# A change to a kernel

A Trainium2 kernel in raw Bass. Each change is traced through the code before it is run; then its result is given, and at the end why.

## The inputs

From the reference program:

~~~python
D_MODEL = 1024
BATCH = 1
SEQ = 512
DEPTH = 1
D_MIX = D_MODEL
D_A = D_MIX // 2
D_B = D_MIX - D_A
HEAD_DIM = 64
N_GROUPS_A = D_A // HEAD_DIM
N_GROUPS_B = D_B // HEAD_DIM
K_SHORT = 3
K_CONFORMER = 31
K_FFN = 3
D_FF = 2816
D_IN = 3 * D_A + 2 * D_B
RMS_EPS = 1e-6
LN_EPS = 1e-5
DEPTH_2 = 2
CHUNK = 64
N_MIXERS = 2
RET_HEADS = 4
RET_DK = D_MODEL // RET_HEADS
RET_DV = 2 * RET_DK
RET_QK = RET_HEADS * RET_DK
RET_VW = RET_HEADS * RET_DV
ROPE_BASE = 10000.0
ATT_HEADS = 16
ATT_DH = D_MODEL // ATT_HEADS
PAST_CHUNKS = 8
BAND_PAST = PAST_CHUNKS * CHUNK
BAND = (PAST_CHUNKS + 1) * CHUNK
MAX_REL = 256
REL_TABLE = MAX_REL + CHUNK
D_FF_2 = 4 * D_MODEL
EPS = 1e-6
_drawn_inputs = setup_inputs
def setup_inputs(seed=0):
    out = dict(first_inputs(seed))
    for name, value in second_inputs(seed + 1).items():
        if name != "x":
            out[name + "_2"] = value
    return out
def setup_inputs(seed=0):
    import zlib
    import numpy as np
    out = dict(_drawn_inputs(seed))
    spreads = {}
    factors = {'ln_b_b': 4.739,
     'ret_gn_g_2': 13.802,
     'att_rel_bias_2': 64.0,
     'mlp_norm_g_2': 4.615,
     'att_w_in_2': 3.485,
     'att_w_out_2': 3.43}
    for name, (base, spread) in spreads.items():
        noise = np.random.default_rng([zlib.crc32(name.encode()), seed]).standard_normal(out[name].shape)
        drawn = base * np.exp(spread * noise) if base else spread * noise
        out[name] = __import__('jax').numpy.asarray(drawn.astype(out[name].dtype))
    for name, factor in factors.items():
        out[name] = (out[name] * factor).astype(out[name].dtype)
    return out
~~~

## The kernel

This version passes the check below. Parts that the changes do not touch are left out, as marked.

~~~python
from contextlib import ExitStack
import concourse.bass as bass
from concourse import mybir
import numpy as np
F32 = mybir.dt.float32
F32R = mybir.dt.float32r
ALU = mybir.AluOpType
ACT = mybir.ActivationFunctionType
P = 128
SEQ = 512
D = 1024
KT = D // P
ST = SEQ // P
HALF = 128
FF = 2816
D_A = 512
TAPS = 31
PADC = TAPS // 2
UPW = SEQ + 2 * PADC
RET_HEADS = 4
ATT_HEADS = 16
MLP_CHUNKS = 4
EPS = 1e-6
# ... lines 24 to 29 stand in the diff
                  ("norm_ffn_g", 8), ("norm_final_g", 8), ("mix_norm_g_2", 16), ("ret_gn_g_2", 16),
                  ("mlp_norm_g_2", 16), ("final_norm_g_2", 8), ("conv_b_w", 124), ("conv_ffn_w", 66)):
# ... lines 32 to 37 stand in the diff
PACKED = 1280
TURNED = ((4, 0, 512), (5, 512, 512), (6, 1024, 256))
SCORES = {0: (2, 0), 2: (2, 128), 3: (3, 0), 1: (2, 0)}
POOL_OUTS = (2, 5)
K4_ORDER = [0, 2, 1, 3, 4, 6, 5, 7]
NATURAL = list(range(KT))
# ... lines 44 to 50 left out
class Counts:
    def __init__(self, engine, sems):
        self.engine = engine
        self.of = {s: Count() for s in sems}
        self.block, self.unit = Count(), Count()
        self.latest = None
    def made(self, sem, k=1):
        self.of[sem].n += k
        self.latest = sem
        return k
    def next(self, sem, k=1):
        self.of[sem].n += k
        return self.of[sem].value()
    def now(self, sem):
        return self.of[sem].value()
    def own(self):
        return self.latest, self.of[self.latest].value()
    def repeat(self, turns, body):
        every = [*self.of.values(), self.block, self.unit]
        before = [x.n for x in every]
# ... lines 71 to 74 left out
        with self.engine.Fori(1, turns) as i:
            for x, b, p in zip(every, before, per):
                x.n, x.per, x.turn = b, p, i
            body(i)
        for x, b, p in zip(every, before, per):
            assert x.n - b == p
            x.n, x.turn = b + turns * p, None
# ... lines 82 to 87 stand in the diff
            return ctx.enter_context(nc.sbuf_tensor(name, shape, dt))
        x = sb("x", [P, KT, SEQ])
        xh = sb("xh", [P, KT, SEQ], F32R)
        xl = sb("xl", [P, KT, SEQ], F32R)
        hh = sb("hid_hi", [P, KT, SEQ], F32R)
        hl = sb("hid_lo", [P, KT, SEQ], F32R)
        raw = sb("raw", [P, 2, 2048])
        wh = sb("w_hi", [P, 2, 2048], F32R)
        wl = sb("w_lo", [P, 2, 2048], F32R)
        qh = sb("q_hi", [P, 2, SEQ], F32R)
# ... lines 98 to 102 left out
        pth = sb("probs_t_hi", [P, PACKED], F32R)
        ptl = sb("probs_t_lo", [P, PACKED], F32R)
        work = sb("work", [P, 8448])
        r_bc = sb("r_bc", [P, SEQ])
        ssq = sb("ssq", [P, SEQ])
        sq = sb("sq", [P, SEQ])
        ident = sb("ident", [P, P])
# ... lines 110 to 115 stand in the diff
        ms, root, rc, t4 = (cols[:, 4 * k:4 * k + 4] for k in range(4))
        ms2, r1c = cols[:, 16:20], cols[:, 20:24]
        mv = cols[:, 24:32].rearrange("p (i c) -> p i c", c=2)
        mx, nmx, rs, rinv = (cols[:, 32 + 4 * k:36 + 4 * k] for k in range(4))
        bn = cols[:, 48:54]
        def part(at, *shape):
            n = int(np.prod(shape))
            v = work[:, at:at + n]
# ... lines 124 to 129 stand in the diff
        sg, o_sb, ptf = part(3072, 4, SEQ), part(5120, ST, SEQ), part(7168, PACKED)
        squares = part(5124, 4, SEQ)
        bias, probs = part(0, 4, SEQ), part(2048, 2, PACKED)
        def prow(name, r):
            at, n = ROWS[name]
            assert r < n if isinstance(r, int) else True
            if isinstance(r, int):
                return prm[:, at + r:at + r + 1]
            return prm[:, bass.ds(r + at, 1)]
        sems = []
        def sem(name):
            sems.append(ctx.enter_context(nc.semaphore(name)))
            return sems[-1]
# ... lines 143 to 147 left out
        unit_taken = sem("unit_taken")
        x_added = sem("x_added")
        x_ready = sem("x_ready")
        hid_ready = sem("hid_ready")
        hi_made = sem("hi_made")
        curve_made = sem("curve_made")
        to_hi = sem("to_hi")
        to_curve = sem("to_curve")
        stats_in = sem("stats_in")
        stats_done = sem("stats_done")
# ... lines 158 to 165 left out
        dve_step = sem("dve_step")
        x_landed = [sem(f"x_landed{i}") for i in range(X_LOADS)]
# ... lines 168 to 173 left out
        r_ready = sem("r_ready")
        out_dve = sem("out_dve")
# ... lines 176 to 181 stand in the diff
        n_blocks = sum({"mix": 14, "ffn": 34, "ret": 32, "mlp0": 32, "att": 16, "mlp1": 32}[f] for f in phases)
        def next_prep(f):
# ... lines 184 to 186 left out
            return {"ffn": ("norm", "norm_ffn_g", 0), "ret": ("double", "mix_norm_g_2", 0),
# ... lines 188 to 190 left out
        def _(sp):
            c = Counts(sp, sems)
            def load(matrix, k0, nk, c0, width):
                slot = c.block.n % 2
                if c.block.beyond(1):
                    sp.wait_ge(w_lo, 2 * c.block.value(-1))
                dst = raw[:, slot, 0:nk * width].rearrange("p (k c) -> p k c", k=nk)
                rows = slice(k0, k0 + nk) if isinstance(k0, int) else bass.ds(k0, nk)
                wide = slice(c0, c0 + width) if isinstance(c0, int) else bass.ds(c0, width)
# ... lines 200 to 205 stand in the diff
            def outs_k8(matrix, k0, nk=KT):
                for b in range(4):
                    load(matrix, k0, nk, 256 * b, 256)
            for f in phases:
                if f == "mix":
                    for j in range(2):
                        load(w_in, 0, KT, 3 * D_A + 256 * j, 256)
# ... lines 213 to 258 left out
        def _(pool):
# ... lines 260 to 273 left out
        def _(pe):
# ... lines 275 to 282 left out
            def unit8(rhs, nk=KT, order=None, ready=None, fresh=False, slot=None, half=None, ahead=1):
# ... lines 284 to 290 left out
                order = order or list(range(nk))
                for n, k in enumerate(order):
# ... lines 293 to 295 left out
                    mm = product(ps[:, c.unit.n % banks[0], :], a, [t[:, k, :] for t in rhs], n == 0, n == nk - 1)
                mm.then_inc(unit_done, c.made(unit_done))
                c.unit.n += 1
            def unit4(rhs, k0, ready=None, fresh=False, bank0=None):
                slot, half = c.unit.n // 2 % 2, c.unit.n % 2
                pe.wait_ge(w_lo, c.unit.value(1))
                pe.wait_ge(unit_taken, c.unit.value(0 if fresh else -1))
                w = weights(slot, 512)
                for m in range(2):
                    for k in range(4):
                        if ready and m == 0:
                            pe.wait_ge(ready, c.next(ready))
                        f = half + 2 * m
                        a = [t[:, k, P * f:P * (f + 1)] for t in w]
                        bank = (2 * half if bank0 is None else bank0) + m
                        mm = product(ps[:, bank, :], a, [t[:, k0 + k, :] for t in rhs], k == 0, k == 3)
                mm.then_inc(unit_done, c.made(unit_done))
                c.unit.n += 1
            def unit_v(lhs):
# ... lines 315 to 318 left out
                for m in range(2):
                    s = 2 * half + m
                    for k in range(KT):
                        a = [t[:, k, P * s:P * (s + 1)] for t in lhs]
                        mm = product(ps[:, c.unit.n % banks[0], 256 * m:256 * (m + 1)], a, [t[:, k, :] for t in w],
# ... lines 324 to 326 left out
            def column_sums(src, col=0):
                for i in range(ST):
                    mm = nc.tensor.matmul(ps[:, 4, col + i:col + i + 1], src[:, P * i:P * (i + 1)], ones[:, 0:1],
                                          start=True, stop=True, skip_group_check=True)
                return mm
            def stats(second=None):
                pe.wait_ge(stats_in, c.next(stats_in))
                mm = column_sums(ssq)
                if second is not None:
                    mm = column_sums(second, 4)
                mm.then_inc(stats_done, c.made(stats_done))
            def spread():
                pe.wait_ge(stats_in, c.next(stats_in))
                for i in range(ST):
                    mm = nc.tensor.matmul(ps[:, 5, P * i:P * (i + 1)], ones[:, :], diag[:, i, :],
# ... lines 342 to 351 stand in the diff
                            others = 0 if fresh else banks[0] - 1 - n
                            if c.unit.beyond(others):
                                pe.wait_ge(unit_taken, c.unit.value(-others))
                        slot, half = (c.unit.n // 2 + n) % 2 if across else c.unit.n // 2 % 2, 0 if across else n
                        w = weights(slot, 256)
                        for k in part:
                            if n == 0:
                                pe.wait_ge(ready, c.next(ready))
                            a = [t[:, k, HALF * half:HALF * (half + 1)] for t in w]
                            mm = product(ps[:, (c.unit.n + n) % banks[0], :], a, [t[:, k, :] for t in rhs],
                                         k == order[0], k == order[-1])
                        if not first:
# ... lines 364 to 371 stand in the diff
            order = NATURAL
# ... lines 373 to 388 stand in the diff
                    order = K4_ORDER
                if f == "ffn":
                    def chunk(i, tiles=8, first=False):
                        if first:
                            first_units(order)
                        for _ in range(4 if first else 0, 2 * tiles):
                            unit8(X)
# ... lines 396 to 401 left out
                    order = NATURAL
                if f == "ret":
                    def head(h, first=False):
# ... lines 405 to 415 left out
                        for j in range(ST):
                            n = SEQ - P * j
                            for t in range(2):
                                mm = product(ps[:, 4 + j, 0:n], [v[:, t, P * j:P * (j + 1)] for v in (kh, kl)],
# ... lines 420 to 425 left out
                        for i in range(ST):
                            if i >= 2:
                                pe.wait_ge(o_taken, c.next(o_taken))
                            for j in range(i + 1):
                                at = BY_KEY[j] + P * (i - j)
                                mm = product(ps[:, 6 + i % 2, :], [v[:, at:at + P] for v in (pth, ptl)],
# ... lines 432 to 437 left out
                        for j in range(4):
                            for i in range(ST):
                                mm = nc.tensor.transpose(ps[:, 4 + j, P * i:P * (i + 1)],
# ... lines 441 to 448 left out
                    order = K4_ORDER
                if f in ("mlp0", "mlp1"):
# ... lines 451 to 460 left out
                    order = NATURAL
                if f == "att":
# ... lines 463 to 468 left out
                    def scores(h, tiles):
# ... lines 470 to 472 left out
                        for i in tiles:
# ... lines 474 to 479 left out
                            mm = product(ps[:, bank, at:at + n], [v[rows, t, P * i:P * (i + 1)] for v in (qh, ql)],
# ... lines 481 to 483 left out
                    def turn(h):
                        pe.wait_ge(p_ready, c.next(p_ready))
                        for bank, at, n in TURNED:
                            for j in range(ST):
                                if not at <= BY_KEY[j] < at + n:
                                    continue
                                for i in range(j, ST):
                                    src = BY_QUERY[i] + P * j
                                    o = BY_KEY[j] - at + P * (i - j)
                                    mm = nc.tensor.transpose(ps[:, bank, o:o + P], probs[:, h % 2, src:src + P], ident[:, :])
                            mm.then_inc(turned, c.made(turned))
                    def mix(h):
# ... lines 496 to 498 left out
                        for j in range(ST):
                            t = h % 4 // 2
                            n = SEQ - P * j
                            mm = product(ps[:, 7, P * j:SEQ], [v[:, j, P * t:P * (t + 1)] for v in (avh, avl)],
# ... lines 503 to 510 stand in the diff
                    banks[0] = 2
                    unit_v(X)
                    pe.wait_ge(unit_taken, c.unit.n - 1)
                    scores(0, SCORES)
                    unit_v(X)
# ... lines 516 to 546 left out
                    for _ in range(3):
                        unit4(H, 4)
                    order = K4_ORDER
            stats()
            spread()
        @block.scalar
        def _(act):
            c = Counts(act, sems)
# ... lines 555 to 562 stand in the diff
                for _ in range(n):
                    place = c.of[w_hi]
                    halves = place.n
                    if place.turn is None and halves >= 2 * n_blocks:
# ... lines 567 to 571 left out
                    nc.scalar.activation(view[0], view[1], ACT.Copy).then_inc(w_hi, c.made(w_hi))
            def after_unit():
                act.wait_ge(unit_done, c.next(unit_done))
                c.unit.n += 1
                convert()
            def make_root():
                act.wait_ge(to_curve, c.next(to_curve))
                nc.scalar.activation(root, ms, ACT.Sqrt).then_inc(curve_made, c.made(curve_made))
# ... lines 580 to 610 left out
            def value_hi(dst, c0):
                act.wait_ge(unit_done, c.unit.value(1))
                u, half = c.unit.n, c.unit.n % 2
                for m in range(2):
                    s = 2 * half + m
                    last = nc.scalar.activation(dst[:, s, c0:c0 + 256], ps[:, u % banks[0], 256 * m:256 * (m + 1)],
# ... lines 617 to 624 left out
            for d in range(KT):
                act.wait_ge(x_landed[d * X_LOADS // KT], 16)
                nc.scalar.activation(xh[:, d, :], x[:, d, :], ACT.Copy, scale=prow("norm_mix_g", d)).then_inc(
# ... lines 628 to 630 left out
            for d in range(KT):
                nc.scalar.activation(x_squares[:, d, :], x[:, d, :], ACT.Square).then_inc(curve_made, c.made(curve_made))
# ... lines 633 to 636 left out
            act.dma_start(bias_dram, skewed).then_inc(ext_stored, 16)
            for f in phases:
# ... lines 639 to 645 stand in the diff
                            nc.scalar.activation(gbuf[:, t, :], gbuf[:, t, :], ACT.Sigmoid).then_inc(curve_made, c.made(curve_made))
                        if u >= 16:
# ... lines 648 to 656 stand in the diff
                        nc.scalar.activation(cacc[:, t, :], cacc[:, t, :], ACT.Silu, scale=prow("ln_b_g", t),
                                                   bias=prow("ln_b_b", t)).then_inc(act_step, c.made(act_step))
                        act.wait_ge(*c.own())
                        nc.scalar.activation(hh[:, 4 + t, :], cacc[:, t, :], ACT.Copy).then_inc(hi_made, c.made(hi_made))
                    out_units4(nxt)
                if f == "ffn":
                    for dst, src in ((cos, cos_c), (sin, sin_c), (decay, decay_c)) if "ret" in phases else ():
                        act.dma_start(dst, src).then_inc(tab_landed, 16)
# ... lines 665 to 674 left out
                    make_root()
# ... lines 676 to 678 left out
                if f == "ret":
                    def head(h, prepare=None):
# ... lines 681 to 686 stand in the diff
                            act.wait_ge(unit_done, c.next(unit_done))
                            c.unit.n += 1
# ... lines 689 to 692 left out
                        for j in range(ST):
                            act.wait_ge(to_hi, c.next(to_hi))
                            cut = slice(BY_KEY[j], BY_KEY[j] + SEQ - P * j)
                            nc.scalar.activation(pth[:, cut], ptf[:, cut], ACT.Copy).then_inc(hi_made, c.made(hi_made))
                        v_unit(3)
                        def gate(j):
                            taken()
                            nc.scalar.activation(sg[:, j, :], sg[:, j, :], ACT.Silu).then_inc(curve_made, c.made(curve_made))
                            after_unit()
                        gate(0)
                        for i in range(ST):
                            act.wait_ge(mixed_done, c.next(mixed_done))
                            nc.scalar.activation(o_sb[:, i, :], ps[:, 6 + i % 2, :], ACT.Copy).then_inc(curve_made, c.made(curve_made))
                        make_root()
                        gate(1)
                        gate(2)
                        for j in range(3):
                            hi_of(hh[:, j, :], sg[:, j, :])
# ... lines 711 to 717 stand in the diff
                    head(2)
                    head(3, nxt)
# ... lines 720 to 732 left out
                if f == "att":
                    banks[0] = 2
                    make_root()
                    def qk_unit(n):
                        taken()
                        dst = (qh, kh)[n % 2]
# ... lines 739 to 748 left out
                    def exps(h):
                        act.wait_ge(to_curve, c.next(to_curve))
                        for i in range(ST):
                            cut = slice(BY_QUERY[i], BY_QUERY[i] + P * (i + 1))
                            last = nc.scalar.activation(probs[:, h % 2, cut], probs[:, h % 2, cut], ACT.Exp,
# ... lines 754 to 797 left out
        def _(dve):
# ... lines 799 to 803 left out
            def refine(signal=dve_step):
                dve.wait_ge(curve_made, c.next(curve_made))
                V.reciprocal(rc, root).then_inc(dve_step, c.made(dve_step))
                dve.wait_ge(dve_step, c.now(dve_step))
                V.tensor_tensor(t4, rc, rc, ALU.mult).then_inc(dve_step, c.made(dve_step))
                dve.wait_ge(dve_step, c.now(dve_step))
                V.tensor_tensor(t4, t4, ms, ALU.mult).then_inc(dve_step, c.made(dve_step))
                dve.wait_ge(dve_step, c.now(dve_step))
                V.tensor_scalar(t4, t4, -0.5, 1.5, ALU.mult, ALU.add).then_inc(dve_step, c.made(dve_step))
                dve.wait_ge(dve_step, c.now(dve_step))
                V.tensor_tensor(rc, rc, t4, ALU.mult).then_inc(signal, c.made(signal))
                dve.wait_ge(signal, c.now(signal))
            def mean_square(n, eps):
                V.tensor_scalar(ms, ps[:, 4, 0:ST], 1.0 / n, eps, ALU.mult, ALU.add).then_inc(to_curve, c.made(to_curve))
            def diagonals(col, spread=True):
                for i in range(ST):
                    V.tensor_scalar(diag[:, i, :], ident[:, :], col[:, i:i + 1], None, ALU.mult).then_inc(
                        dve_step if i < ST - 1 else stats_in, c.made(dve_step if i < ST - 1 else stats_in))
                if spread:
                    dve.wait_ge(stats_done, c.next(stats_done))
# ... lines 824 to 860 left out
            def out_units8(prepare=None):
                for d in range(KT):
                    dve.wait_ge(unit_done, c.next(unit_done))
                    signal = x_added if prepare else unit_taken
# ... lines 865 to 868 left out
            def out_units4(prepare=None, between=None):
                for n, d in enumerate(K4_ORDER):
# ... lines 871 to 874 left out
                    signal = x_added if prepare else ends
# ... lines 876 to 899 left out
            for d in range(2, KT):
                dve.wait_ge(curve_made, c.next(curve_made))
                dve.wait_ge(dve_step, c.now(dve_step))
                signal = stats_in if d == KT - 1 else dve_step
                V.tensor_tensor(ssq[:, :], ssq[:, :], x_squares[:, d, :], ALU.add).then_inc(signal, c.made(signal))
            dve.wait_ge(*c.own())
# ... lines 906 to 909 left out
            V.memset(upad[:, :, 0:PADC], 0.0).then_inc(dve_step, c.made(dve_step))
            V.memset(upad[:, :, PADC + SEQ:UPW], 0.0).then_inc(dve_step, c.made(dve_step))
            V.memset(apad[:, :, 0:1], 0.0).then_inc(dve_step, c.made(dve_step))
            V.memset(apad[:, :, SEQ + 1:SEQ + 2], 0.0).then_inc(dve_step, c.made(dve_step))
            for f in phases:
# ... lines 915 to 921 stand in the diff
                                k = conv_at[t]
# ... lines 923 to 935 stand in the diff
                        elif c.unit.n >= 8:
                            conv(1, 4)
                    for j in range(2):
                        for t in range(2):
                            scaled(upad[:, 2 * j + t, PADC:PADC + SEQ])
                            if j:
                                conv_step()
                        for t in range(2):
                            scaled(gbuf[:, t, :])
                        for t in range(2):
                            dve.wait_ge(curve_made, c.next(curve_made))
                            u = upad[:, 2 * j + t, PADC:PADC + SEQ]
                            V.tensor_tensor(u, u, gbuf[:, t, :], ALU.mult).then_inc(dve_step, c.made(dve_step))
                            dve.wait_ge(dve_step, c.now(dve_step))
                        if j:
                            conv_step()
                    for t in range(4):
                        scaled(apad[:, t, 1:1 + SEQ])
                        conv_step()
                    for t in range(4):
                        scaled(gbuf[:, t % 2, :])
                        dve.wait_ge(*c.own())
                        a = apad[:, t, 1:1 + SEQ]
                        V.tensor_tensor(a, a, gbuf[:, t % 2, :], ALU.mult).then_inc(dve_step, c.made(dve_step))
                        dve.wait_ge(dve_step, c.now(dve_step))
                        conv_step()
                    dve.wait_ge(ext_stored, 16)
                    for t in range(4):
# ... lines 964 to 967 left out
                        V.tensor_scalar(y, apad[:, t, 0:SEQ], prow("conv_a_w", t), None, ALU.mult).then_inc(dve_step, c.made(dve_step))
                        dve.wait_ge(dve_step, c.now(dve_step))
                        for k in (1, 2):
                            V.scalar_tensor_tensor(y, apad[:, t, k:k + SEQ], prow("conv_a_w", 4 * k + t), y,
                                                           ALU.mult, ALU.add).then_inc(dve_step, c.made(dve_step))
                            dve.wait_ge(dve_step, c.now(dve_step))
                        V.tensor_tensor(y, y, gbuf[:, t % 2, :], ALU.mult).then_inc(to_hi, c.made(to_hi))
                        dve.wait_ge(to_hi, c.now(to_hi))
                        conv_step()
                    hid_lo(3, ybuf[:, 1, :])
# ... lines 978 to 1012 stand in the diff
                                hid_lo(4 + t, tiles[t])
                    out_units4(between=layer_norm)
                    out_units4(nxt)
                if f == "ffn":
                    V.memset(gpad[:, :, 0:1], 0.0).then_inc(dve_step, c.made(dve_step))
                    V.memset(gpad[:, :, SEQ + 1:SEQ + 2], 0.0).then_inc(dve_step, c.made(dve_step))
                    def chunk(i, tiles=8, prepare=None):
                        for b in range(tiles // 2):
# ... lines 1021 to 1032 left out
                            for t in range(2):
                                scaled(hval[:, t, :])
                                dve.wait_ge(*c.own())
                                dve.wait_ge(curve_made, c.next(curve_made))
# ... lines 1037 to 1039 left out
                        hid_lo(tiles - 1, hval[:, 1, :])
                        out_units8(prepare)
                    factor()
                    chunk(0)
                    chunk(1)
# ... lines 1045 to 1063 stand in the diff
                    dve.wait_ge(tab_landed, 48)
                    for t in (cos, sin):
                        V.tensor_tensor(t, t, r_bc[:, :], ALU.mult).then_inc(dve_step, c.made(dve_step))
                    dve.wait_ge(*c.own())
                    def rope(hi, lo, take_r1=False):
                        dve.wait_ge(unit_done, c.next(unit_done))
                        dve.wait_ge(unit_done, c.next(unit_done))
                        a, b = ps[:, c.unit.n % 4, :], ps[:, (c.unit.n + 1) % 4, :]
# ... lines 1072 to 1080 stand in the diff
                            dve.wait_ge(stats_done, c.next(stats_done))
                            V.tensor_copy(ssq[:, :], ps[:, 5, :]).then_inc(dve_step, c.made(dve_step))
                        dve.wait_ge(hi_made, c.next(hi_made))
                        dve.wait_ge(*c.own())
                        V.tensor_tensor(lo[:, :, :], sg[:, 0:2, :], hi[:, :, :].bitcast(F32), ALU.subtract).then_inc(qk_ready, c.made(qk_ready))
                        dve.wait_ge(*c.own())
                    def score_lo(j):
                        cut = slice(BY_KEY[j], BY_KEY[j] + SEQ - P * j)
                        dve.wait_ge(hi_made, c.next(hi_made))
                        V.tensor_tensor(ptl[:, cut], ptf[:, cut], pth[:, cut].bitcast(F32), ALU.subtract).then_inc(
                            pt_ready, c.made(pt_ready))
# ... lines 1092 to 1098 stand in the diff
                        for n in range(3):
                            v_unit(n)
                        for j in range(ST):
# ... lines 1102 to 1106 left out
                            V.tensor_tensor(ptf[:, cut], ps[:, 4 + j, 0:n], dec, ALU.mult).then_inc(to_hi, c.made(to_hi))
                            if j:
                                score_lo(j - 1)
# ... lines 1110 to 1118 stand in the diff
                            V.bn_stats(bn, o_sb[:, i, :]).then_inc(dve_step, c.made(dve_step))
                            dve.wait_ge(dve_step, c.now(dve_step))
                            V.bn_aggr(mv[:, i, :], bn).then_inc(o_taken, c.made(o_taken))
                            dve.wait_ge(o_taken, c.now(o_taken))
                        V.tensor_scalar(ms, mv[:, :, 1], EPS, None, ALU.add).then_inc(to_curve, c.made(to_curve))
                        refine_root()
                        for i in range(ST):
                            V.tensor_scalar(o_sb[:, i, :], o_sb[:, i, :], mv[:, i, 0:1], rc2[:, i:i + 1],
                                                 ALU.subtract, ALU.mult).then_inc(p_ready, c.made(p_ready))
                        scaled(sg[:, 1, :])
                        scaled(sg[:, 2, :])
                        def gated(j):
                            dve.wait_ge(turned, c.next(turned))
                            if j:
                                dve.wait_ge(curve_made, c.next(curve_made))
                            g = prow("ret_gn_g_2", 4 * h + j)
                            V.scalar_tensor_tensor(sg[:, j, :], ps[:, 4 + j, :], g, sg[:, j, :], ALU.mult, ALU.mult).then_inc(to_hi, c.made(to_hi))
                        for j in range(3):
                            gated(j)
                            if j:
                                hid_lo(j - 1, sg[:, j - 1, :])
                        scaled(sg[:, 3, :])
# ... lines 1141 to 1146 stand in the diff
                        dve.wait_ge(curve_made, c.next(curve_made))
                        V.reciprocal(rc2, root).then_inc(dve_step, c.made(dve_step))
                        dve.wait_ge(dve_step, c.now(dve_step))
                        V.tensor_tensor(ms2, rc2, rc2, ALU.mult).then_inc(dve_step, c.made(dve_step))
                        dve.wait_ge(dve_step, c.now(dve_step))
                        V.tensor_tensor(ms2, ms2, ms, ALU.mult).then_inc(dve_step, c.made(dve_step))
                        dve.wait_ge(dve_step, c.now(dve_step))
                        V.tensor_scalar(ms2, ms2, -0.5, 1.5, ALU.mult, ALU.add).then_inc(dve_step, c.made(dve_step))
                        dve.wait_ge(dve_step, c.now(dve_step))
                        V.tensor_tensor(rc2, rc2, ms2, ALU.mult).then_inc(dve_step, c.made(dve_step))
                        dve.wait_ge(dve_step, c.now(dve_step))
                    def value_lo(hi, lo, c0):
# ... lines 1159 to 1161 left out
                        for m in range(2):
                            s = 2 * half + m
                            signal = unit_taken if m else dve_step
# ... lines 1165 to 1190 left out
                if f == "att":
                    banks[0] = 2
                    factor()
                    def value_lo():
# ... lines 1195 to 1197 left out
                        for m in range(2):
                            s = 2 * half + m
                            signal = unit_taken if m else dve_step
# ... lines 1201 to 1223 left out
                    def normalise(h):
# ... lines 1225 to 1227 left out
                        for i in range(ST):
                            cut = slice(BY_QUERY[i], BY_QUERY[i] + P * (i + 1))
                            signal = p_ready if i == ST - 1 else dve_step
# ... lines 1231 to 1241 left out
                    def out_narrow(n):
                        dve.wait_ge(unit_done, c.next(unit_done))
                        for m in range(2):
                            d = K4_ORDER[2 * n + m]
                            signal = unit_taken if m else dve_step
# ... lines 1247 to 1330 left out
~~~

## The check

Each version is built for the chip and then run in the instruction-level simulator with its race detector on. The run must end, and the outputs must be finite and agree with the reference within bounds. A version can fail by a data race, a semaphore race, a deadlock, NaN or inf, wrong values, a read of memory that it has not written, or a refusal by the build. The simulator fills memory that was never written with NaN and refuses most reads of bytes that still belong to an earlier tile.

## Change 1, to the kernel above

~~~diff
--- before.py
+++ after.py
@@ -24,6 +24,7 @@
 LN_EPS = 1e-5
 REL = 320
 MASKED = -3.0e38
+MIX_UNITS = 20
 ROWS = {}
 _at = 0
 for _name, _n in (("norm_mix_g", 8), ("conv_a_w", 12), ("conv_b_b", 4), ("ln_b_g", 4), ("ln_b_b", 4),
@@ -32,6 +33,9 @@
     ROWS[_name] = (_at, _n)
     _at += _n
 N_ROWS = _at
+TENSOR_TAPS = 9
+FIRST_TAP_UNIT = MIX_UNITS - TENSOR_TAPS
+FIRST_TAP = [0, 0, TENSOR_TAPS, TENSOR_TAPS]
 X_LOADS = 4
 BY_KEY = [0, 640, 1024, 512]
 BY_QUERY = [0, 1024, 128, 512]
@@ -82,6 +86,7 @@
 def build(nc, phases, x_in, w_in, w_out, w_gate, w_up, w_down, ret_w_in, ret_w_out, att_w_in,
           att_w_out, w1, w2, rel_bias, params, consts, out):
     ident_c, cos_c, sin_c, decay_c = consts
+    x_tiles = x_in.rearrange("(k p) s -> p k s", p=P)
     ctx = ExitStack()
     with ctx:
         def sb(name, shape, dt=F32):
@@ -110,6 +115,7 @@
         ones = sb("ones", [P, P])
         prm = sb("prm", [P, N_ROWS])
         cols = sb("cols", [P, 64])
+        tap_w = sb("tap_w", [P, 4, 2, P])
         ps = ctx.enter_context(nc.psum_tensor("ps", [P, 8, SEQ], F32))
         bias_dram = nc.dram_tensor("bias_by_query", (ATT_HEADS, P, SEQ), F32).ap()
         diag = sq[:, :].rearrange("p (i c) -> p i c", i=ST)
@@ -124,6 +130,7 @@
             return v if len(shape) == 1 else v.rearrange("p (a b) -> p a b", a=shape[0])
         upad, cacc, apad, gbuf, ybuf = (part(0, 4, UPW), part(2168, 4, SEQ), part(4216, 4, SEQ + 2),
                                         part(6272, 2, SEQ), part(7296, 2, SEQ))
+        ln_squares = [apad[:, t, 0:SEQ] for t in range(4)]
         x_squares, ext = part(0, KT, SEQ), work[0:ATT_HEADS, 7296:7936]
         gpad, gconv, gact, hval = part(3072, 2, SEQ + 2), part(4100, 2, SEQ), part(5124, 2, SEQ), part(6148, 2, SEQ)
         cos, sin, decay = part(0, SEQ), part(512, SEQ), part(1024, RET_HEADS, SEQ)
@@ -176,6 +183,9 @@
         out_pool = sem("out_pool")
         out_stored = sem("out_stored")
         ones_set = sem("ones_set")
+        taps_made = sem("taps_made")
+        taps_done = sem("taps_done")
+        conv_done = sem("conv_done")
         act_step = sem("act_step")
         turned_before_att = 4 * RET_HEADS if "ret" in phases else 0
         block = ctx.enter_context(nc.Block())
@@ -200,6 +210,8 @@
                 src = matrix.rearrange("(k p) f -> p k f", p=P)[:, rows, wide]
                 sp.dma_start(dst, src).then_inc(w_landed[slot], c.made(w_landed[slot], 16))
                 c.block.n += 1
+            n = KT // X_LOADS
+            sp.dma_start(x[:, 0:n, :], x_tiles[:, 0:n, :]).then_inc(x_landed[0], 16)
             def outs_k4(matrix, k0):
                 for b in range(2):
                     load(matrix, k0, 4, 512 * b, 512)
@@ -342,10 +354,13 @@
                                           start=True, stop=True, skip_group_check=True)
                 mm.then_inc(stats_done, c.made(stats_done))
             X, H = (xh, xl), (hh, hl)
-            def unit_pair(rhs, nk=KT, order=None, ready=None, fresh=False, late=2, across=False):
+            def unit_pair(rhs, nk=KT, order=None, ready=None, fresh=False, across=False, between=None):
                 order = order or list(range(nk))
+                late = nk // 2
                 for part in (order[:-late], order[-late:]):
                     for n in range(2):
+                        if between and n and part[0] != order[0]:
+                            between()
                         first = part[0] == order[0]
                         if first:
                             pe.wait_ge(w_lo, c.unit.value(1 + (2 * n if across else n)))
@@ -364,8 +379,7 @@
                             mm.then_inc(unit_done, c.made(unit_done))
                 c.unit.n += 2
             def first_units(order, double=False):
-                unit_pair(X, order=order, ready=x_ready, fresh=True)
-                stats(r_bc if double else None)
+                unit_pair(X, order=order, ready=x_ready, fresh=True, between=lambda: stats(r_bc if double else None))
                 unit8(X)
                 spread()
                 unit8(X)
@@ -373,16 +387,27 @@
             for f in phases:
                 if f == "mix":
                     first_units(order)
-                    for _ in range(4, 20):
+                    for u in range(4, MIX_UNITS):
                         unit8(X)
+                        g = u - FIRST_TAP_UNIT
+                        if g < 0:
+                            continue
+                        pe.wait_ge(taps_made, c.next(taps_made))
+                        for m in range(2):
+                            mm = nc.tensor.matmul(ps[:, 6 + m, :], tap_w[:, g % 4, m, :], upad[:, 2 + m, g:g + SEQ],
+                                                  start=g == 0, stop=g == TENSOR_TAPS - 1, skip_group_check=True)
+                    mm.then_inc(taps_done, c.made(taps_done))
                     unit4(H, 0, ready=hid_ready, fresh=True)
+                    for t in range(4):
+                        pe.wait_ge(conv_done, c.next(conv_done))
+                        mm = nc.tensor.matmul(ps[:, 5, :], ones[:, :], cacc[:, t, :], start=t == 0, stop=t == 3,
+                                              skip_group_check=True)
+                    mm.then_inc(stats_done, c.made(stats_done))
+                    unit4(H, 0)
                     stats()
                     unit4(H, 0)
                     spread()
                     unit4(H, 0)
-                    stats()
-                    unit4(H, 0)
-                    spread()
                     unit4(H, 4, ready=hid_ready)
                     for _ in range(3):
                         unit4(H, 4)
@@ -503,8 +528,7 @@
                                          [v[:, BY_KEY[j]:BY_KEY[j] + n] for v in (pth, ptl)], j == 0, j == ST - 1)
                         mm.then_inc(mixed_done, c.made(mixed_done))
                     banks[0] = 4
-                    unit_pair(X, order=order, ready=x_ready, fresh=True, across=True)
-                    stats()
+                    unit_pair(X, order=order, ready=x_ready, fresh=True, across=True, between=stats)
                     qk_unit(2)
                     spread()
                     qk_unit(3)
@@ -555,8 +579,8 @@
             act.dma_start(prm[:, :], params).then_inc(p_landed, 16)
             for i in range(X_LOADS):
                 n = KT // X_LOADS
-                src = x_in.rearrange("(k p) s -> p k s", p=P)
-                act.dma_start(x[:, n * i:n * (i + 1), :], src[:, n * i:n * (i + 1), :]).then_inc(x_landed[i], 16)
+                if i:
+                    act.dma_start(x[:, n * i:n * (i + 1), :], x_tiles[:, n * i:n * (i + 1), :]).then_inc(x_landed[i], 16)
             act.dma_start(ident[:, :], ident_c).then_inc(c_landed, 16)
             act.dma_start(ext[:, 255:575], rel_bias).then_inc(ext_landed, 16)
             def convert(n=1):
@@ -639,7 +663,13 @@
                 nxt = next_prep(f)
                 if f == "mix":
                     make_root()
-                    for u in range(20):
+                    for u in range(MIX_UNITS):
+                        g = u - FIRST_TAP_UNIT + 2
+                        if 0 <= g < TENSOR_TAPS:
+                            for m in range(2):
+                                last = nc.scalar.activation(tap_w[:, g % 4, m, :], ident[:, :], ACT.Copy,
+                                                            scale=prow("conv_b_w", 4 * g + 2 + m))
+                            last.then_inc(taps_made, c.made(taps_made))
                         if u in (2, 3, 6, 7):
                             t = u % 2
                             taken()
@@ -648,9 +678,12 @@
                             hi_of(hh[:, u - 16, :], ybuf[:, u % 2, :])
                         after_unit()
                     after_unit()
-                    after_unit()
+                    for t in range(4):
+                        act.wait_ge(to_curve, c.next(to_curve))
+                        nc.scalar.activation(ln_squares[t], cacc[:, t, :], ACT.Square).then_inc(curve_made, c.made(curve_made))
                     after_unit()
                     make_root()
+                    after_unit()
                     after_unit()
                     for t in range(4):
                         act.wait_ge(to_curve, c.next(to_curve))
@@ -681,6 +714,8 @@
                         for dst in (qh, kh):
                             hi_of(dst[:, :, :], sg[:, 0:2, :])
                             after_unit()
+                            if h == 0 and dst is qh:
+                                make_root()
                             after_unit()
                         def v_unit(n):
                             value_hi(hh[:, 4:8, :], 256 * (n // 2))
@@ -711,7 +746,6 @@
                         gate(3)
                         hi_of(hh[:, 3, :], sg[:, 3, :])
                         out_units4(prepare)
-                    make_root()
                     make_root()
                     head(0)
                     head(1)
@@ -915,7 +949,7 @@
                 nxt = next_prep(f)
                 if f == "mix":
                     factor()
-                    conv_at = [0] * 4
+                    conv_at = list(FIRST_TAP)
                     def conv(pair, taps):
                         for _ in range(taps):
                             for t in (2 * pair, 2 * pair + 1):
@@ -923,13 +957,15 @@
                                 if k == TAPS:
                                     continue
                                 conv_at[t] += 1
-                                dve.wait_ge(dve_step, c.of[dve_step].n - (1 if k else 0))
+                                first, last = k == FIRST_TAP[t], k == TAPS - 1
+                                dve.wait_ge(dve_step, c.of[dve_step].n - (0 if first or last else 1))
                                 src, w = upad[:, t, k:k + SEQ], prow("conv_b_w", 4 * k + t)
-                                if k == 0:
+                                signal = conv_done if last and t < 2 else dve_step
+                                if first:
                                     i = V.tensor_scalar(cacc[:, t, :], src, w, prow("conv_b_b", t), ALU.mult, ALU.add)
                                 else:
                                     i = V.scalar_tensor_tensor(cacc[:, t, :], src, w, cacc[:, t, :], ALU.mult, ALU.add)
-                                i.then_inc(dve_step, c.made(dve_step))
+                                i.then_inc(signal, c.made(signal))
                     def conv_step():
                         if conv_at[1] < TAPS:
                             conv(0, 4)
@@ -978,35 +1014,30 @@
                     while conv_at[3] < TAPS:
                         conv_step()
                     dve.wait_ge(*c.own())
-                    def total(src):
-                        V.tensor_tensor(ssq[:, :], src[0], src[1], ALU.add).then_inc(dve_step, c.made(dve_step))
-                        dve.wait_ge(dve_step, c.now(dve_step))
-                        V.tensor_tensor(ssq[:, :], ssq[:, :], src[2], ALU.add).then_inc(dve_step, c.made(dve_step))
-                        dve.wait_ge(dve_step, c.now(dve_step))
-                        V.tensor_tensor(ssq[:, :], ssq[:, :], src[3], ALU.add).then_inc(stats_in, c.made(stats_in))
+                    dve.wait_ge(taps_done, c.next(taps_done))
+                    for t in (2, 3):
+                        V.tensor_tensor(cacc[:, t, :], cacc[:, t, :], ps[:, 4 + t, :], ALU.add).then_inc(conv_done, c.made(conv_done))
                     tiles = [cacc[:, t, :] for t in range(4)]
-                    ln_squares = [apad[:, t, 0:SEQ] for t in range(4)]
-                    total(tiles)
                     def layer_norm(n):
                         if n == 0:
                             dve.wait_ge(stats_done, c.next(stats_done))
-                            V.tensor_scalar(t4, ps[:, 4, 0:ST], 1.0 / D_A, None, ALU.mult).then_inc(dve_step, c.made(dve_step))
-                            dve.wait_ge(dve_step, c.now(dve_step))
-                            diagonals(t4)
+                            dve.wait_ge(*c.own())
+                            for t in tiles:
+                                V.scalar_tensor_tensor(t, ps[:, 5, :], -1.0 / D_A, t, ALU.mult, ALU.add).then_inc(
+                                    to_curve, c.made(to_curve))
+                            dve.wait_ge(curve_made, c.next(curve_made, 2))
+                            V.tensor_tensor(ssq[:, :], ln_squares[0], ln_squares[1], ALU.add).then_inc(dve_step, c.made(dve_step))
+                            for t in (2, 3):
+                                dve.wait_ge(dve_step, c.now(dve_step))
+                                dve.wait_ge(curve_made, c.next(curve_made))
+                                signal = stats_in if t == 3 else dve_step
+                                V.tensor_tensor(ssq[:, :], ssq[:, :], ln_squares[t], ALU.add).then_inc(signal, c.made(signal))
                         if n == 1:
-                            for t in tiles:
-                                V.tensor_tensor(t, t, ps[:, 5, :], ALU.subtract).then_inc(dve_step, c.made(dve_step))
-                            dve.wait_ge(*c.own())
-                            for t, s in zip(tiles, ln_squares):
-                                V.tensor_tensor(s, t, t, ALU.mult).then_inc(dve_step, c.made(dve_step))
-                            dve.wait_ge(*c.own())
-                            total(ln_squares)
-                        if n == 2:
                             dve.wait_ge(stats_done, c.next(stats_done))
                             mean_square(D_A, LN_EPS)
                             refine()
                             diagonals(rc)
-                        if n == 3:
+                        if n == 2:
                             for t in tiles:
                                 V.tensor_tensor(t, t, ps[:, 5, :], ALU.mult).then_inc(to_curve, c.made(to_curve))
                             for t in range(4):
@@ -1045,19 +1076,12 @@
                     chunk(2, 6, nxt)
                 if f == "ret":
                     dve.wait_ge(stats_done, c.next(stats_done))
+                    V.tensor_scalar(r1c, ps[:, 4, 0:ST], 1.0 / D, EPS, ALU.mult, ALU.add).then_inc(dve_step, c.made(dve_step))
                     V.tensor_scalar(ms2, ps[:, 4, ST:2 * ST], 1.0 / D, None, ALU.mult).then_inc(dve_step, c.made(dve_step))
-                    mean_square(D, EPS)
+                    dve.wait_ge(dve_step, c.now(dve_step))
+                    V.scalar_tensor_tensor(ms, r1c, EPS, ms2, ALU.mult, ALU.add).then_inc(to_curve, c.made(to_curve))
+                    dve.wait_ge(to_curve, c.now(to_curve))
                     refine()
-                    V.tensor_copy(r1c, rc).then_inc(dve_step, c.made(dve_step))
-                    dve.wait_ge(dve_step, c.now(dve_step))
-                    V.tensor_tensor(t4, rc, rc, ALU.mult).then_inc(dve_step, c.made(dve_step))
-                    dve.wait_ge(dve_step, c.now(dve_step))
-                    V.tensor_tensor(t4, t4, ms2, ALU.mult).then_inc(dve_step, c.made(dve_step))
-                    dve.wait_ge(dve_step, c.now(dve_step))
-                    V.tensor_scalar(ms, t4, EPS, None, ALU.add).then_inc(to_curve, c.made(to_curve))
-                    refine()
-                    V.tensor_tensor(rc, rc, r1c, ALU.mult).then_inc(dve_step, c.made(dve_step))
-                    dve.wait_ge(dve_step, c.now(dve_step))
                     diagonals(rc)
                     V.tensor_copy(r_bc[:, :], ps[:, 5, :]).then_inc(dve_step, c.made(dve_step))
                     dve.wait_ge(dve_step, c.now(dve_step))
@@ -1072,9 +1096,9 @@
                         V.tensor_tensor(sg[:, 0, :], a, cos, ALU.mult).then_inc(dve_step, c.made(dve_step))
                         V.tensor_tensor(sg[:, 1, :], a, sin, ALU.mult).then_inc(dve_step, c.made(dve_step))
                         V.tensor_tensor(sg[:, 2, :], b, sin, ALU.mult).then_inc(dve_step, c.made(dve_step))
-                        V.tensor_tensor(sg[:, 3, :], b, cos, ALU.mult).then_inc(dve_step, c.made(dve_step))
-                        dve.wait_ge(dve_step, c.now(dve_step))
-                        V.tensor_tensor(sg[:, 0, :], sg[:, 0, :], sg[:, 2, :], ALU.subtract).then_inc(unit_taken, c.made(unit_taken, 2))
+                        V.tensor_tensor(sg[:, 3, :], b, cos, ALU.mult).then_inc(unit_taken, c.made(unit_taken, 2))
+                        dve.wait_ge(unit_taken, c.now(unit_taken))
+                        V.tensor_tensor(sg[:, 0, :], sg[:, 0, :], sg[:, 2, :], ALU.subtract).then_inc(dve_step, c.made(dve_step))
                         V.tensor_tensor(sg[:, 1, :], sg[:, 1, :], sg[:, 3, :], ALU.add).then_inc(to_hi, c.made(to_hi))
                         c.unit.n += 2
                         if take_r1:
@@ -1092,7 +1116,9 @@
                     def head(h, prepare=None, first=False):
                         rope(qh, ql)
                         if first:
-                            diagonals(r1c, spread=False)
+                            V.tensor_copy(ms, r1c).then_inc(to_curve, c.made(to_curve))
+                            refine_root()
+                            diagonals(rc2, spread=False)
                         rope(kh, kl, take_r1=first)
                         def v_unit(n):
                             value_lo(hh[:, 4:8, :], hl[:, 4:8, :], 256 * (n // 2))
@@ -1110,9 +1136,6 @@
                         score_lo(ST - 1)
                         v_unit(3)
                         scaled(sg[:, 0, :])
-                        if first:
-                            for d in range(KT):
-                                V.tensor_tensor(x[:, d, :], x[:, d, :], ssq[:, :], ALU.mult).then_inc(dve_step, c.made(dve_step))
                         c.next(curve_made)
                         for i in range(ST):
                             dve.wait_ge(curve_made, c.next(curve_made))
@@ -1141,6 +1164,10 @@
                         hid_lo(2, sg[:, 2, :])
                         gated(3)
                         hid_lo(3, sg[:, 3, :])
+                        if first:
+                            for d in range(KT):
+                                V.tensor_tensor(x[:, d, :], x[:, d, :], ssq[:, :], ALU.mult).then_inc(dve_step, c.made(dve_step))
+                            dve.wait_ge(dve_step, c.now(dve_step))
                         out_units4(prepare)
                     rc2 = t4
                     def refine_root():
~~~

### Trace

1. The diff in order.
   - Constants: `MIX_UNITS = 20`, `TENSOR_TAPS = 9`, so `FIRST_TAP_UNIT = 11` and `FIRST_TAP = [0, 0, 9, 9]`.
   - `x_tiles`; x load 0 moves from the ACT queue to SP, still on `x_landed[0]`.
   - New `tap_w` [P,4,2,P], 4 KiB per partition; `ln_squares` named earlier; semaphores `taps_made`, `taps_done`, `conv_done`.
   - `unit_pair`: `late = nk // 2`, and a `between` hook carrying `stats`.
   - PE mix: tap matmuls into banks 6 and 7 and the ones·`cacc` sum into bank 5. One stats/spread round goes.
   - ACT mix: tap diagonals, squares into `apad`, `make_root` placement.
   - ACT ret: the second `make_root` moves into head 0.
   - DVE mix: conv starts at `FIRST_TAP`, last taps signal `conv_done`, layer norm rewritten.
   - DVE ret: combined double norm, `rope` signals swapped, `r1` root delayed, x scaling moved later.

2. x load: does SP's copy keep its consumer wait? ACT waits `x_landed[0] >= 16`, and one DMA supplies 16. Other consumers use the same semaphore. Closed.

3. `tap_w` slots. ACT makes tap g at u = 9+g: g=0 at 9, g=4 at 13, g=8 at 17. PE uses tap g after unit 11+g. Can g=4 overwrite slot 0 under the g=0 matmul? ACT at u=13 has passed `after_unit` for unit 12, and PE issued the g=0 matmuls between units 11 and 12. The Trainium skill's tensor-engine page says matmuls start and complete in program order, so unit 12's `unit_done` covers them. The reader waits `taps_made` 1..9, attached to the m=1 activation, and ACT is strict FIFO. `ident` landed before the DVE diagonals that gated the first `spread`, which precedes unit 5. The slots hold.

4. Tap arithmetic. `scale=prow("conv_b_w", 4*g+2+m)` matches DVE's `4*k+t` with t=2+m. DVE takes k=9..30 for t=2,3 and the bias enters at k=9; PE takes 0..8. Total 31. Banks 6 and 7 each have one group, start at g=0 and stop at g=8. DVE adds `ps[:, 4+t, :]`, banks 6 and 7, after `taps_done`. Values agree.

5. Who writes `upad[:, 2+m, g:g+SEQ]` before the first tap? DVE pass j=1 scales units 4 and 5 into `upad` 2 and 3, scales units 6 and 7 into `gbuf`, then rewrites each tile: `V.tensor_tensor(u, u, gbuf[:, t, :], ALU.mult).then_inc(dve_step, ...)`. The eighth `unit_taken` comes with unit 7's scaling, before both multiplies. The ninth, for unit 8, comes after them.

6. Which wait on PE covers those multiplies at g=0? The tap itself waits only `taps_made >= 1`. ACT made that after `unit_done` 9; its last printed contact with this data is the sigmoid at u=7, which precedes the multiplies because they wait for it through `curve_made`. So `taps_made` carries nothing about them.
   The other route is the bank wait before unit 11. In the printed `unit_pair` form, `others = banks[0] - 1` = 3 and the wait is `unit_taken >= 11 - 3 = 8`. Eight is reached before the multiplies; nine would be needed. The body of `unit8` between its header and its matmuls is partly left out, so its exact wait is unseen, but four rotating banks require only this value. The `dve_step` semaphore is not waited on by PE here. No printed line orders DVE's two gate multiplies on `upad` 2 and 3 before the g=0 read.

7. Later taps: after unit 12 the same rule gives `unit_taken >= 9`, which follows the multiplies on DVE's strict FIFO. At g=4 the value is 12, at g=8 it is 16. Only g=0 is exposed. In time, DVE would have to lag about three units, so values may still be right; the missing edge remains.

8. Conv waits. For t=0, k=30 waits the full `dve_step` count and signals `conv_done`; t=1 follows likewise. At k=9 for t=2 the full count is waited. A middle tap waits n-1, and its predecessor on the same tile is two increments back. PE's four `conv_done` waits 1..4 match two last taps and two adds, all from DVE. Closed.

9. Layer norm. PE: unit4, sum into bank 5, unit4, `stats`, unit4, `spread`, unit4. DVE at n=0 centres `cacc` by −sum/512, signalling `to_curve` four times; ACT squares four times; DVE takes `curve_made` by 2+1+1, then signals `stats_in`. `apad` is free because its reads precede `to_curve` on DVE. Bank 5 is rewritten by `spread` only after diagonals, later than centring. ACT still has four `after_unit` calls after the loop. The rounds balance.

10. Pair hook. With nk=8, late=4: `between` runs once, at n=1 in the second part, after n=0 has waited for all eight `ready`. `stats_in` does not depend on this pair's `unit_done` in the printed lines. No cycle appears.

11. Ret norm. With a = mean+eps, the old product is (1/√a)/√(ms2/a+eps) = 1/√(ms2+eps·a); `ms = r1c*EPS + ms2` gives that. Head 0 then roots a separately: DVE's `to_curve` after `rope(qh, ql)` meets ACT's `make_root` after the q `hi_of`. Both sides count one.

12. `rope`: does waiting on `unit_taken` cover the three products signalled on `dve_step`? The fourth product comes later on the FIFO engine, and its completion increment is awaited. The subtract's `dve_step` precedes `to_hi`. The x multiplication precedes `out_units4` with an awaited `dve_step`; `ssq` has no printed rewrite between. Both close.

13. Weighing: arithmetic, banks and counts close. The finding is the g=0 tap matmul after unit 11 reading `upad` 2 and 3, with only the eighth `unit_taken` plausibly behind it while the gate multiplies come after that increment. It is an ordering gap, and the race detector is expected to meet it first. The unseen wait inside `unit8` leaves real doubt. The forecast is a data race on `upad`.

Verdict before the run: it fails with a data race (chance of passing: 45 in 100).

### Result

The version failed with a data race.

~~~text
RaceCondition: Single-core race (core 0)
READ(work) without proper synchronization with prior op WRITE(work) which is DVE instruction #59, but this READ is only synchronized with DVE instructions through #58.
Prior Instruction I-11528 : DVE TensorTensor wait:S[curve_made]>=12 out=[dt.float32@work_set+1099:[[8448, 128], [1, 512]]] in=[dt.float32@work_set+1099:[[8448, 128], [1, 512]], dt.float32@work_set+6272:[[8448, 128], [1, 512]]] op=AluOpType.mult  update:S[dve_step]++1
Current Instruction I-901 :  PE Matmult wait:S[taps_made]>=1 out=[dt.float32@ps_set+3072:[[4096, 128], [1, 512]]] in=[dt.float32@work_set+1084:[[8448, 128], [1, 512]], dt.float32@tap_w_set:[[1024, 128], [1, 128]]] start_tensor_calc=True stop_tensor_calc=False tile_size=(128, 128) tile_position=(0, 0) 
~~~

## Trying a fix

Step 6 found it: PE's I-901 is the `g=0`, `m=0` tap reading `work` from 1084, and DVE's I-11528, #59, is the gate multiply at 1099, beyond the covered #58. The repair has PE await the ninth `unit_taken`, which follows both multiplies, before that tap.

~~~diff
--- before.py
+++ after.py
@@ -393,4 +393,6 @@
                         if g < 0:
                             continue
+                        if g == 0:
+                            pe.wait_ge(unit_taken, c.unit.n - 3)
                         pe.wait_ge(taps_made, c.next(taps_made))
                         for m in range(2):
~~~

After unit 11 `c.unit.n` is 12, so PE waits for `unit_taken >= 9`, raised by unit 8's scaling after both awaited multiplies; `m=1` is covered too. Unit 8 is already issued, so no cycle appears, and no count changes. Later taps have unit 12's likely equal wait. The remaining risk is a second fault that this race hid, in the layer norm or head 0 of the ret phase; a pass is likelier. Chance of passing: 82 in 100.

The patched version passed the check.

The pass confirms that `unit_taken >= 9` before tap `g=0` orders both multiplies; the patched version was not run on a chip. It cures the fault. Since `scaled` and `unit8` are left out, the ninth increment's source and unit 12's wait are readings. The count orders slightly more than the fault needs: the first two tap matmuls also wait for DVE's intervening `conv_step()` and unit 8's scaling. No other printed place needs mending.

## Why change 1 failed

In the printed lines, before the change, only DVE read `upad` in the mix phase, and its own `dve_step` waits protected the convolution's reads. The change gave PE a read of it, and a bank-release count covers the release it counts and what DVE did before it, not a later rewrite of the data. The Trainium skill's overview calls unsynced concurrent access to the same memory by independent engines a real hazard. A chip could therefore convolve ungated values whenever DVE lags.

The trace in hindsight. The forecast was right. Step 6 decided it: no wait on PE is shown to reach the gate multiplies, and the run bore that out.

One clause of step 6 is false: the sigmoid at u=7 need not precede both multiplies. Each multiply takes one `curve_made`, so the t=0 multiply, the one in the message, waits only for the sigmoid at u=6, and the t=1 multiply waits for the one at u=7. The conclusion stands, since no printed ACT wait covers either multiply.

Recounted: by the inferred rule of step 7, the `unit_taken` value is 9 at g=1, 12 at g=4 and 16 at g=8; ACT passes nine units before making tap 0; `conv_done` receives two last taps and two adds.

Step 6 rested on the left-out wait in `unit8`, inferred from `unit_pair`. The failing run settles that doubt for g=0. Neither run tests step 7 alone: the patched version waits for the ninth `unit_taken` before g=0, and that wait also stands before every later tap on PE. The trace named no second fault.

To carry over. When a change gives an engine a new read of a buffer that another engine writes, find the increment made by the last write that the read needs, or, if that write is a compute instruction, one made by a later compute instruction on that engine, and check that the reader's waits reach it, directly or through another engine. A bank-release count may stop one instruction short.
